# A change to a kernel

A Trainium2 kernel in Tile for eight cores. Each change is traced through the code before it is run; then its result is given, and at the end why.

## The inputs

From the reference program:

~~~python
D_MODEL = 1024
BATCH = 1
SEQ = 2048
DEPTH = 1
PLE_DIM = 256
MIX_WIDTH = D_MODEL
HEAD_DIM = 64
ATT_WIDTH = MIX_WIDTH // 2
N_ATT_HEADS = ATT_WIDTH // HEAD_DIM
SG_WIDTH = MIX_WIDTH - ATT_WIDTH
N_SG_GROUPS = 8
SG_GROUP_DIM = SG_WIDTH // N_SG_GROUPS
CHUNK = 128
Q_BLOCK = 128
D_FF = 4 * D_MODEL
IN_PROJ_WIDTH = 3 * ATT_WIDTH + N_ATT_HEADS + 2 * SG_WIDTH
EPS = 1e-6
kernel_name = "hybrid_fox_gmlp_sandwich_ple"
_drawn_inputs = setup_float32
def setup_float32(seed: int = 0) -> dict:
    key = jax.random.key(0)
    ks = jax.random.split(key, 24)
    n = jax.random.normal
    f32 = jnp.float32
    def gain(k, shape):
        return 1.0 + 0.05 * n(k, shape, f32)
    x = n(ks[0], (BATCH, SEQ, D_MODEL), f32)
    p = n(ks[1], (DEPTH, BATCH, SEQ, PLE_DIM), f32)
    w_in = n(ks[2], (DEPTH, D_MODEL, IN_PROJ_WIDTH), f32) * D_MODEL ** -0.5
    f_bias = (jnp.linspace(1.0, 5.0, N_ATT_HEADS, dtype=f32)[None, :]
              + 0.1 * n(ks[3], (DEPTH, N_ATT_HEADS), f32))
    sg_ln_g = gain(ks[4], (DEPTH, SG_WIDTH))
    sg_ln_b = 0.02 * n(ks[5], (DEPTH, SG_WIDTH), f32)
    sg_w = n(ks[6], (DEPTH, N_SG_GROUPS, CHUNK, CHUNK), f32) * CHUNK ** -0.5
    sg_b = 1.0 + 0.02 * n(ks[7], (DEPTH, N_SG_GROUPS, CHUNK), f32)
    att_out_g = gain(ks[8], (DEPTH, ATT_WIDTH))
    sg_out_g = gain(ks[9], (DEPTH, SG_WIDTH))
    w_out = n(ks[10], (DEPTH, MIX_WIDTH, D_MODEL), f32) * MIX_WIDTH ** -0.5
    pre_mix_g = gain(ks[11], (DEPTH, D_MODEL))
    post_mix_g = gain(ks[12], (DEPTH, D_MODEL))
    pre_ffn_g = gain(ks[13], (DEPTH, D_MODEL))
    post_ffn_g = gain(ks[14], (DEPTH, D_MODEL))
    w_ff1 = n(ks[15], (DEPTH, D_MODEL, D_FF), f32) * D_MODEL ** -0.5
    w_ff2 = n(ks[16], (DEPTH, D_FF, D_MODEL), f32) * D_FF ** -0.5
    ple_w = n(ks[17], (DEPTH, PLE_DIM, D_MODEL), f32) * PLE_DIM ** -0.5
    ple_gate_w = n(ks[18], (DEPTH, D_MODEL, D_MODEL), f32) * D_MODEL ** -0.5
    ple_gate_b = 0.02 * n(ks[19], (DEPTH, D_MODEL), f32)
    return {"x": x, "p": p, "w_in": w_in, "f_bias": f_bias,
            "sg_ln_g": sg_ln_g, "sg_ln_b": sg_ln_b, "sg_w": sg_w, "sg_b": sg_b,
            "att_out_g": att_out_g, "sg_out_g": sg_out_g, "w_out": w_out,
            "pre_mix_g": pre_mix_g, "post_mix_g": post_mix_g,
            "pre_ffn_g": pre_ffn_g, "post_ffn_g": post_ffn_g,
            "w_ff1": w_ff1, "w_ff2": w_ff2,
            "ple_w": ple_w, "ple_gate_w": ple_gate_w, "ple_gate_b": ple_gate_b}
def setup_float32(seed=0):
    import zlib
    import numpy as np
    out = dict(_drawn_inputs(seed))
    spreads = {}
    factors = {'sg_ln_g': 25.573, 'sg_ln_b': 59.997, 'sg_b': 45.445, 'ple_gate_b': 29.08}
    for name, (base, spread) in spreads.items():
        noise = np.random.default_rng([zlib.crc32(name.encode()), seed]).standard_normal(out[name].shape)
        drawn = base * np.exp(spread * noise) if base else spread * noise
        out[name] = __import__('jax').numpy.asarray(drawn.astype(out[name].dtype))
    for name, factor in factors.items():
        out[name] = (out[name] * factor).astype(out[name].dtype)
    return out
def setup_inputs():
    return {k: jnp.asarray(v).astype(jnp.bfloat16) for k, v in setup_float32(0).items()}
~~~

## The kernel

This version passes the check below.

~~~python
import numpy as np
from concourse import bass, mybir
from concourse.libnrt import PhysicalAddress, get_dma_mask_from_physical, logical_to_physical_core_id
BF = mybir.dt.bfloat16
F32 = mybir.dt.float32
AF = mybir.ActivationFunctionType
ALU = mybir.AluOpType
AX = mybir.AxisListType
GROUP = [list(range(8))]
EPS = 1e-6
NORM_MAX = 192.0
DECAY_HI = 56.0
DECAY_LO = 25.0
def input_shard_spec():
    return {}
def kernel(tc, ins, outs):
    nc = tc.nc
    pool_cm = tc.sbuf_pool(name="sb", bufs=1)
    pool = pool_cm.__enter__()
    psum_cm = tc.psum_pool(name="ps", bufs=1)
    psum = psum_cm.__enter__()
    E = mybir.EngineType
    ms = tc.manual_schedule(engines={E.PE, E.Activation, E.SP, E.DVE, E.Pool})
    def T(name, shape, dt, off, bufs=1):
        return pool.tile(shape, dt, name=name, tag=name, offset=off, bufs=bufs)
    O_WOUT, O_FF1, O_GATE, O_PLEW, O_BC = 0, 16384, 81920, 98304, 102400
    O_MISC, O_X, O_PLEV, O_H, O_A, O_B = 110592, 115200, 119296, 123392, 131584, 172672
    wout = T("wout", [128, 8, 1024], BF, O_WOUT)
    wff1 = T("wff1", [128, 8, 4096], BF, O_FF1)
    plew = T("plew", [128, 2, 1024], BF, O_PLEW)
    pmg = T("pmg", [128, 1024], BF, O_BC)
    pfg = T("pfg", [128, 1024], BF, O_BC + 2048)
    gbb = T("gbb", [128, 1024], BF, O_BC + 4096)
    lng = T("lng", [128, 512], BF, O_BC + 6144)
    lnb = T("lnb", [128, 512], BF, O_BC + 7168)
    mo = [O_MISC]
    def M(name, shape, dt):
        n = int(np.prod(shape[1:])) * (2 if dt == BF else 4)
        n = (n + 31) // 32 * 32
        t = T(name, shape, dt, mo[0])
        mo[0] += n
        assert mo[0] <= O_X, mo[0]
        return t
    ident = M("ident", [128, 128], BF)
    tri = M("tri", [128, 128], F32)
    onesf = M("onesf", [128, 128], F32)
    halff = M("halff", [128, 128], F32)
    cols = M("cols", [128, 32], BF)
    fbias = M("fbias", [128, 8], BF)
    e0 = M("e0", [128, 128], BF)
    st = M("st", [128, 64], F32)
    p_t = M("p_t", [128, 2, 256], BF)
    pT = M("pT", [128, 2, 2, 128], BF)
    x = T("x", [128, 2, 1024], BF, O_X)
    plev = T("plev", [128, 2, 1024], BF, O_PLEV)
    aT = T("aT", [128, 8, 256], BF, O_H)
    qk_send = T("qk_send", [128, 8, 256], BF, O_H + 4096)
    w_in = T("w_in", [128, 8, 2568], BF, O_A)
    G = O_GATE
    vf_send_f = T("vf_send", [128, 8, 68], F32, G)
    vf_send = vf_send_f[:].bitcast(BF)
    u_t = T("u_t", [128, 2, 512], BF, G + 2176)
    vg_t = T("vg_t", [128, 2, 512], BF, G + 4224)
    sgw = T("sgw", [128, 8, 128], BF, G + 6272)
    sgwT = T("sgwT", [128, 8, 128], BF, G + 8320)
    ysg = T("ysg", [128, 2, 512], BF, G + 10368)
    ysT = T("ysT", [128, 4, 256], BF, G + 12416)
    gpre, gffn, sgb, gato, gsgo = (cols[:, 0:8], cols[:, 8:16], cols[:, 16:24], cols[:, 24:28], cols[:, 28:32])
    y_send = [T("y_send0", [128, 8, 64], BF, G + 14464), T("y_send1", [128, 8, 64], BF, G)]
    qk_all = T("qk_all", [128, 8, 256], BF, O_B)
    vf_all_f = T("vf_all", [128, 8, 68], F32, O_B + 4096)
    vf_all = vf_all_f[:].bitcast(BF)
    qk2 = T("qk2", [128, 8, 256], BF, O_B + 6272)
    W = T("W", [128, 16, 16], F32, O_B + 10368)
    y_rcv = [T("y_rcv0", [128, 8, 64], BF, O_B + 11392), T("y_rcv1", [128, 8, 64], BF, O_B + 12416)]
    O_V = O_B + 13440
    vps, vo = [], O_V
    for b in range(16):
        if b == 14:
            vo = O_A + 32768
        vps.append(T("vp%d" % b, [128, b + 1, 65], BF, vo))
        vo += ((b + 1) * 130 + 31) // 32 * 32
    NP = 5
    O_P = O_V + 14016
    O_AS = O_P + 2048 * NP
    aTn = T("aTn", [128, 8, 256], BF, O_P)
    ms.__enter__()
    pid = nc.scalar.partition_id()
    loads = []
    def after(d, other):
        tc.add_manual_dep(d.ins, other.ins.name,
                          mybir.DependencyInfo(mybir.DependencyClass.Sync, mybir.DependencyReason.DATA),
                          reason="pace")
    def load(out, in_, lag=2, hold=None):
        d = nc.sync.dma_start(out=out, in_=in_)
        if len(loads) >= lag:
            after(d, loads[-lag])
        if hold is not None:
            after(d, hold)
        loads.append(d)
        return d
    win_src = ins["w_in"][0].rearrange("(k p) c -> p k c", p=128)
    def load_win(c0, c1, k0=0, k1=8, lag=2):
        load(w_in[:, k0:k1, c0:c1], win_src[:, k0:k1, c0:c1], lag=lag)
    for t in range(2):
        nc.scalar.dma_start(out=x[:, t, :], in_=ins["x"][0, bass.ds(pid * 128 + t * 1024, 128), :])
    rows1 = T("rows1", [8, 128], BF, O_V + 6400)
    rows2 = T("rows2", [24, 128], BF, O_AS)
    nc.sync.dma_start(out=rows1[:], in_=ins["pre_mix_g"][0].rearrange("(k p) -> k p", p=128))
    load_win(1024, 1544, 0, 2)
    nc.sync.dma_start(out=fbias[:], in_=ins["f_bias"][0:1, :].broadcast_to([128, 8]))
    nc.sync.dma_start(out=rows2[0:8, :], in_=ins["pre_ffn_g"][0].rearrange("(k p) -> k p", p=128))
    nc.sync.dma_start(out=rows2[8:16, :], in_=ins["sg_b"][0])
    for k in (2, 4, 6):
        load_win(1024, 1544, k, k + 2, lag=9)
    nc.sync.dma_start(out=rows2[16:20, :], in_=ins["att_out_g"][0].rearrange("(k p) -> k p", p=128))
    nc.sync.dma_start(out=rows2[20:24, :], in_=ins["sg_out_g"][0].rearrange("(k p) -> k p", p=128))
    def load_half(c0):
        for k2 in range(2):
            load_win(c0, c0 + 512, 4 * k2, 4 * k2 + 4, lag=3)
    load_half(2056)
    load_win(0, 256, lag=3)
    load_win(512, 768, lag=3)
    for tl, nm, n in ((lng, "sg_ln_g", 512), (lnb, "sg_ln_b", 512)):
        nc.sync.dma_start(out=tl[:], in_=ins[nm][0:1, :].broadcast_to([128, n]))
    load_win(256, 512, lag=3)
    load_win(768, 1024, lag=3)
    nc.sync.dma_start(out=sgw[:], in_=ins["sg_w"][0].rearrange("g t s -> t g s"))
    load_half(1544)
    pid_s = nc.sync.partition_id()
    for t in range(2):
        nc.sync.dma_start(out=p_t[:, t, :], in_=ins["p"][0, 0, bass.ds(pid_s * 128 + t * 1024, 128), :])
    ff1_src = ins["w_ff1"][0].rearrange("(k p) c -> p k c", p=128)
    def load_rest(hold):
        wout_src = ins["w_out"][0].rearrange("(k p) c -> p k c", p=128)
        for c in (2, 3, 0, 1):
            load(wout[:, 2 * c:2 * c + 2, :], wout_src[:, 2 * c:2 * c + 2, :], hold=hold if c == 2 else None)
        load(pmg[:], ins["post_mix_g"][0:1, :].broadcast_to([128, 1024]))
        for c in range(16):
            load(wff1[:, :, c * 256:(c + 1) * 256], ff1_src[:, :, c * 256:(c + 1) * 256])
        load(plew[:], ins["ple_w"][0].rearrange("(k p) c -> p k c", p=128))
        for tl, nm, n in ((pfg, "post_ffn_g", 1024), (gbb, "ple_gate_b", 1024)):
            load(tl[:], ins[nm][0:1, :].broadcast_to([128, n]))
    nc.gpsimd.memset(ident[:], 0.0)
    nc.gpsimd.affine_select(out=ident[:], in_=ident[:], pattern=[[-1, 128]], compare_op=ALU.not_equal, fill=1.0, base=0, channel_multiplier=1)
    mhalf = st[:, 60:61]
    nc.gpsimd.memset(mhalf, -0.5)
    nc.gpsimd.memset(vf_send, 1.0)
    nc.gpsimd.memset(onesf[:], 1.0)
    def rstd(dst, src):
        nc.gpsimd.tensor_scalar(out=dst, in0=src, scalar1=EPS, scalar2=None, op0=ALU.add)
        nc.gpsimd.tensor_tensor(out=dst, in0=dst, in1=mhalf, op=ALU.pow)
    def sumsq(out, in_, n, acc):
        nc.vector.scalar_tensor_tensor(out=out, in0=in_, scalar=1.0 / n, in1=in_, op0=ALU.mult, op1=ALU.mult, accum_out=acc)
    def psg(name):
        return psum.tile([128, 512], F32, name=name, tag="g", bufs=2)
    def psgb(name, k):
        return psum.tile([128, k, 128], BF, name=name, tag="g", bufs=2)
    def psS(name):
        return psum.tile([128, 2, 512], F32, name=name, tag="S", bufs=2)
    junk0 = T("junk0", [128, 1024], BF, O_V + 4096)
    rx = st[:, 2:4]
    zz = T("zz", [128, 512], BF, O_V + 9216)
    blk = M("blk", [128, 2], BF)
    fg = M("fg", [128, 8], F32)
    fgi = M("fgi", [128, 2], mybir.dt.int32)
    nc.vector.memset(zz[:], 0.0)
    wm = psS("wm")
    def warm(n):
        for i in range(n):
            nc.tensor.matmul(wm[:, 0, :], zz[:, 0:128], zz[:], start=True, stop=True)
    warm(8)
    pr = psum.tile([128, 8], BF, name="pr", tag="acc0", bufs=1)
    nc.tensor.transpose(pr[:], rows1[:], ident[0:8, 0:8])
    nc.vector.tensor_copy(cols[:, 0:8], pr[:])
    for t in range(2):
        nc.scalar.activation(junk0[:], x[:, t, :], AF.Square, scale=1.0 / 32.0, accum_out=st[:, t:t + 1])
        rstd(rx[:, t:t + 1], st[:, t:t + 1])
        for k2 in range(2):
            pt = psgb("pt", 4)
            for k in range(4):
                kk = 4 * k2 + k
                nc.tensor.transpose(pt[:, k, :], x[:, t, kk * 128:(kk + 1) * 128], ident[:])
            nc.vector.tensor_tensor(out=aT[:, 4 * k2:4 * k2 + 4, t * 128:(t + 1) * 128], in0=pt[:],
                                    in1=gpre[:, 4 * k2:4 * k2 + 4].unsqueeze(2).broadcast_to([128, 4, 128]), op=ALU.mult)
            warm(2)
    nc.gpsimd.memset(halff[:], 1.0)
    nc.gpsimd.affine_select(out=halff[:], in_=halff[:], pattern=[[0, 128]], compare_op=ALU.is_ge, fill=0.0, base=31, channel_multiplier=-1)
    nc.gpsimd.affine_select(out=tri[:], in_=onesf[:], pattern=[[1, 128]], compare_op=ALU.is_ge, fill=0.0, base=0, channel_multiplier=-1)
    nc.gpsimd.memset(blk[:], 0.0)
    nc.gpsimd.memset(blk[0:64, 0:1], 1.0)
    nc.gpsimd.memset(blk[64:128, 1:2], 1.0)
    nc.gpsimd.memset(e0[:], 0.0)
    nc.gpsimd.memset(e0[0:1, :], 1.0)
    pf = psum.tile([128, 2, 8], F32, name="pf", tag="acc0", bufs=1)
    fl = st[:, 16:32].rearrange("p (t h) -> p t h", t=2)
    fe = st[:, 32:48].rearrange("p (t h) -> p t h", t=2)
    def v_proj(t):
        pv = psg("pv")
        for k in range(8):
            nc.tensor.matmul(pv[:], aT[:, k, t * 128:(t + 1) * 128], w_in[:, k, 1024:1536], start=k == 0, stop=k == 7)
        return pv
    def v_evict(t, pv):
        nc.vector.tensor_scalar(out=vf_send[:, :, t * 66:t * 66 + 64], in0=pv[:].rearrange("p (h d) -> p h d", h=8),
                                scalar1=rx[:, t:t + 1], scalar2=None, op0=ALU.mult)
    rbc = T("rbc", [128, 256], F32, O_V + 7168)
    prb = psum.tile([128, 256], F32, name="prb", tag="acc1", bufs=1)
    dgs = [T("dg%d" % t, [128, 128], F32, O_V + 8192 + 512 * t) for t in range(2)]
    pv0 = v_proj(0)
    for t in range(2):
        for k in range(8):
            nc.tensor.matmul(pf[:, t, :], aT[:, k, t * 128:(t + 1) * 128], w_in[:, k, 1536:1544], start=k == 0, stop=k == 7)
    pv1 = v_proj(1)
    for t in range(2):
        nc.vector.tensor_scalar(out=dgs[t][:], in0=ident[:], scalar1=rx[:, t:t + 1], scalar2=None, op0=ALU.mult)
    v_evict(0, pv0)
    for t in range(2):
        nc.vector.scalar_tensor_tensor(out=fl[:, t, :], in0=pf[:, t, :], scalar=rx[:, t:t + 1], in1=fbias[:], op0=ALU.mult, op1=ALU.add)
    nc.vector.scalar_tensor_tensor(out=fe, in0=fl, scalar=-1.0, in1=fl, op0=ALU.mult, op1=ALU.max)
    nc.scalar.activation(fe, fe, AF.Exp, scale=-1.0)
    nc.scalar.activation(fe, fe, AF.Ln, bias=1.0)
    v_evict(1, pv1)
    for t in range(2):
        nc.tensor.matmul(prb[:, t * 128:(t + 1) * 128], onesf[:], dgs[t][:], start=True, stop=True)
    nc.vector.tensor_copy(rbc[:], prb[:])
    lfs = vf_send_f[:, :, 66:68]
    nc.vector.scalar_tensor_tensor(out=lfs.rearrange("p h t -> p t h"), in0=fl, scalar=0.0, in1=fe, op0=ALU.min, op1=ALU.subtract)
    with tc.collective(replica_groups=GROUP, shared_outs=[vf_all_f[:]], sems=1, stream="vf") as cc:
        (recv,) = cc.sems
        cc.remote_dma_broadcast_einops(vf_all_f[:], vf_send_f[:], remote_sem=recv, rearrange="R p S t -> S p R t")
        cc.wait_inc(recv, 16, acquire=[vf_all_f[:]])
    for k2 in range(4):
        nc.vector.tensor_tensor(out=aTn[:, 2 * k2:2 * k2 + 2, :], in0=aT[:, 2 * k2:2 * k2 + 2, :], in1=rbc[:].unsqueeze(1).broadcast_to([128, 2, 256]), op=ALU.mult)
    def sg_weights():
        pr2 = psum.tile([128, 24], BF, name="pr2", tag="acc1", bufs=1)
        nc.tensor.transpose(pr2[:], rows2[:], ident[0:24, 0:24])
        nc.vector.tensor_copy(cols[:, 8:32], pr2[:])
        pw = psgb("pw", 8)
        for g in range(8):
            nc.tensor.transpose(pw[:, g, :], sgw[:, g, :], ident[:])
        nc.vector.tensor_copy(sgwT[:], pw[:])
    def sg_mask():
        nc.gpsimd.affine_select(out=sgw[:], in_=sgw[:], pattern=[[0, 8], [-1, 128]], compare_op=ALU.is_ge, fill=0.0, base=0, channel_multiplier=1)
    def uv(c, dst, t):
        pu = psg("pu")
        for k in range(8):
            nc.tensor.matmul(pu[:], aT[:, k, t * 128:(t + 1) * 128], w_in[:, k, c:c + 512], start=k == 0, stop=k == 7)
        act = nc.scalar.activation(dst[:, t, :], pu[:], AF.Gelu_apprx_tanh, scale=rx[:, t:t + 1])
        return act
    bsts = [M("bst%d" % t, [128, 8], F32) for t in range(2)]
    def ln_a(t):
        nc.vector.bn_stats(out=bsts[t][:, 0:6], in_=vg_t[:, t, :])
        nc.vector.bn_aggr(out=bsts[t][:, 6:8], in_=bsts[t][:, 0:6])
        rstd(bsts[t][:, 7:8], bsts[t][:, 7:8])
    def ln_b(t):
        bst = bsts[t]
        nc.vector.tensor_scalar(out=vg_t[:, t, :], in0=vg_t[:, t, :], scalar1=bst[:, 6:7], scalar2=bst[:, 7:8], op0=ALU.subtract, op1=ALU.mult)
        nc.vector.tensor_tensor(out=vg_t[:, t, :], in0=vg_t[:, t, :], in1=lng[:], op=ALU.mult)
        nc.vector.tensor_tensor(out=vg_t[:, t, :], in0=vg_t[:, t, :], in1=lnb[:], op=ALU.add)
    def sg_mix(t):
        pm = psg("pm")
        for g in range(8):
            nc.tensor.matmul(pm[:, g * 64:(g + 1) * 64], sgwT[:, g, :], vg_t[:, t, g * 64:(g + 1) * 64], start=True, stop=True)
        ys3 = ysg[:, t, :].rearrange("p (g d) -> p g d", g=8)
        nc.vector.tensor_tensor(out=ys3, in0=pm[:].rearrange("p (g d) -> p g d", g=8), in1=sgb.unsqueeze(2).broadcast_to([128, 8, 64]), op=ALU.add)
        nc.vector.tensor_tensor(out=ysg[:, t, :], in0=ysg[:, t, :], in1=u_t[:, t, :], op=ALU.mult)
    def sg_norm(t):
        sumsq(u_t[:, t, :], ysg[:, t, :], 512, st[:, 4 + t:5 + t])
        rstd(st[:, 6 + t:7 + t], st[:, 4 + t:5 + t])
    def sg_scale(t):
        nc.vector.tensor_scalar(out=ysg[:, t, :], in0=ysg[:, t, :], scalar1=st[:, 6 + t:7 + t], scalar2=None, op0=ALU.mult)
    pys = {}
    def sg_transpose_mm(t):
        pys[t] = psgb("py", 4)
        for k in range(4):
            nc.tensor.transpose(pys[t][:, k, :], ysg[:, t, k * 128:(k + 1) * 128], ident[:])
    def sg_transpose_ev(t):
        nc.vector.tensor_tensor(out=ysT[:, :, t * 128:(t + 1) * 128], in0=pys[t][:], in1=gsgo.unsqueeze(2).broadcast_to([128, 4, 128]), op=ALU.mult)
    def ple_t(t):
        pp = psgb("pp", 2)
        for k in range(2):
            nc.tensor.transpose(pp[:, k, :], p_t[:, t, k * 128:(k + 1) * 128], ident[:])
        nc.vector.tensor_copy(pT[:, t, :, :], pp[:])
    def ple_m(t, big):
        for n in range(2):
            for k in range(2):
                nc.tensor.matmul(big[n], pT[:, t, k, :], plew[:, k, n * 512:(n + 1) * 512], start=k == 0, stop=k == 1)
            nc.scalar.copy(plev[:, t, n * 512:(n + 1) * 512], big[n])
    def qk_proj():
        for mt in range(4):
            for w in range(2):
                pq = psg("pq")
                for k in range(8):
                    nc.tensor.matmul(pq[:, 0:256], w_in[:, k, w * 512 + mt * 128:w * 512 + mt * 128 + 128], aTn[:, k, :], start=k == 0, stop=k == 7)
                for hh in range(2):
                    hs = slice(hh * 64, hh * 64 + 64)
                    on_dve = hh == 1 if mt == 3 else w == 0 and mt != 2
                    eng = nc.vector.tensor_copy if on_dve else nc.scalar.copy
                    eng(qk_send[w * 64:w * 64 + 64, mt * 2 + hh, :], pq[hs, 0:256])
                yield mt, w
    cw = T("cw", [128, 5, 16], F32, O_AS + 1088)
    def cumulative():
        nc.vector.tensor_copy(cw[:, 0, :].rearrange("p (t r) -> p r t", t=2), vf_all_f[:, :, 66:68])
        pc = psum.tile([128, 3, 16], F32, name="pc", tag="acc0", bufs=1)
        for i, m in enumerate((tri, onesf, halff)):
            nc.tensor.matmul(pc[:, i, :], m[:], cw[:, 0, :], start=True, stop=True)
        nc.vector.tensor_copy(cw[:, 2:5, :], pc[:])
        nc.vector.tensor_tensor_scan(out=cw[:, 1, :], data0=cw[:, 3, :], data1=cw[:, 3, :], initial=0.0, op0=ALU.add, op1=ALU.bypass)
        nc.vector.tensor_tensor(out=cw[:, 1, :], in0=cw[:, 1, :], in1=cw[:, 3, :], op=ALU.subtract)
        nc.vector.tensor_tensor(out=cw[:, 2, :], in0=cw[:, 2, :], in1=cw[:, 1, :], op=ALU.add)
        nc.vector.tensor_tensor(out=cw[:, 4, :], in0=cw[:, 4, :], in1=cw[:, 1, :], op=ALU.add)
        nc.vector.tensor_tensor(out=W[:], in0=cw[:, 4, :].unsqueeze(2).broadcast_to([128, 16, 16]), in1=cw[:, 2, :].unsqueeze(1).broadcast_to([128, 16, 16]), op=ALU.subtract)
        nc.vector.tensor_scalar(out=W[:], in0=W[:], scalar1=DECAY_HI, scalar2=None, op0=ALU.min)
        dd, ok = cw[:, 0, :], cw[:, 1, :]
        nc.vector.tensor_tensor(out=dd, in0=cw[:, 2, :], in1=cw[:, 4, :], op=ALU.subtract)
        nc.vector.tensor_scalar(out=ok, in0=dd, scalar1=-DECAY_HI, scalar2=None, op0=ALU.is_ge)
        nc.vector.scalar_tensor_tensor(out=ok, in0=dd, scalar=DECAY_LO, in1=ok, op0=ALU.is_le, op1=ALU.mult)
        nc.vector.tensor_reduce(out=fg[:, 4:6], in_=ok.rearrange("p (t r) -> p t r", t=2), axis=AX.X, op=ALU.min)
    sq = T("sq", [128, 2, 8, 128], BF, O_P + 4096)
    sc = fg[:, 0:2]
    def flag_a(t):
        ts = slice(t * 128, (t + 1) * 128)
        if t == 0:
            nc.vector.tensor_tensor(out=sq[:, t, :, :], in0=qk_all[:, :, ts], in1=qk_all[:, :, ts], op=ALU.mult)
        else:
            nc.scalar.activation(sq[:, t, :, :], qk_all[:, :, ts], AF.Square)
    def flag_n(t):
        pn = psum.tile([128, 16], F32, name="pn", tag="acc0", bufs=1) if t == 0 else psg("pn")
        for r in range(8):
            nc.tensor.matmul(pn[:, 2 * r:2 * r + 2], sq[:, t, r, :], blk[:], start=True, stop=True)
        return pn
    def flag_b(t, pn):
        nc.vector.tensor_reduce(out=fg[:, 2:3], in_=pn[:, 0:16], axis=AX.X, op=ALU.max)
        nc.vector.scalar_tensor_tensor(out=fg[:, 3:4], in0=fg[:, 2:3], scalar=NORM_MAX, in1=fg[:, 4 + t:5 + t], op0=ALU.is_le, op1=ALU.mult)
    def flag_k(t):
        pk = psum.tile([128, 1], F32, name="pk", tag="acc1", bufs=1) if t == 0 else psg("pk")
        nc.tensor.matmul(pk[:, 0:1], onesf[:], fg[:, 3:4], start=True, stop=True)
        return pk
    def flag_c(t, pk):
        if t == 0:
            nc.vector.tensor_scalar(out=sc[:, 0:1], in0=pk[:, 0:1], scalar1=127.5, scalar2=0.125, op0=ALU.is_ge, op1=ALU.mult)
        else:
            nc.vector.scalar_tensor_tensor(out=sc[:, 1:2], in0=pk[:, 0:1], scalar=127.5, in1=sc[:, 0:1], op0=ALU.is_ge, op1=ALU.mult)
            nc.vector.tensor_scalar(out=fgi[:], in0=sc, scalar1=8.0, scalar2=None, op0=ALU.mult)
    def make_vp(b):
        eng = nc.gpsimd if b % 2 else nc.vector
        for t in range(2):
            n = min(8, b + 1 - 8 * t)
            if n > 0:
                eng.tensor_tensor(out=vps[b][:, 8 * t:8 * t + n, :], in0=vf_all[:, 0:n, t * 66:t * 66 + 65],
                                  in1=W[:, b, 8 * t:8 * t + n].unsqueeze(2).broadcast_to([128, n, 65]), op=ALU.mult)
    uv(2056, vg_t, 0)
    ln_a(0)
    for mt_w in qk_proj():
        if mt_w == (1, 0):
            ln_b(0)
        if mt_w == (2, 0):
            cumulative()
        if mt_w == (3, 0):
            nc.scalar.activation(W[:], W[:], AF.Exp)
    with tc.collective(replica_groups=GROUP, shared_outs=[qk_all[:]], sems=1, stream="qk") as cc:
        (recv,) = cc.sems
        cc.remote_dma_broadcast_einops(qk_all[:], qk_send[:], remote_sem=recv, rearrange="R p S t -> S p R t")
        cc.wait_inc(recv, 16, acquire=[qk_all[:]])
    sg_mask()
    for b in (0, 1, 2, 3):
        make_vp(b)
    load_rest(uv(2056, vg_t, 1))
    ln_a(1)
    for b in (4, 5, 7):
        make_vp(b)
    uv(1544, u_t, 0)
    ln_b(1)
    qk_ev = qk_all[:].rearrange("p (r two) t -> p r two t", two=2)
    qk2_ev = qk2[:].rearrange("p (r two) t -> p r two t", two=2)
    qk3 = T("qk3", [128, 4, 128], BF, G)
    def raw_copies():
        nc.vector.tensor_copy(qk3[64:128, :, :], qk_all[0:64, 0:4, 0:128])
        nc.vector.tensor_copy(qk3[0:64, 0:2, :], qk_ev[64:128, 0:2, 0, 0:128])
    def qk_copies(t):
        ts = slice(t * 128, (t + 1) * 128)
        kw = dict(scalar2=8.0, op0=ALU.mult, op1=ALU.mult)
        hi, lo = sc[64:128, t:t + 1], sc[0:64, t:t + 1]
        nc.vector.tensor_scalar(out=qk2[64:128, :, ts], in0=qk_all[0:64, :, ts], scalar1=lo, **kw)
        nc.vector.tensor_scalar(out=qk2_ev[0:64, :, 0, ts], in0=qk_ev[64:128, :, 0, ts], scalar1=hi, **kw)
        if t == 1:
            nc.vector.tensor_scalar(out=qk2_ev[0:64, :, 1, 0:128], in0=qk_ev[64:128, :, 0, 0:128], scalar1=hi, **kw)
    def warm2(n):
        w2 = psg("w2")
        for i in range(n):
            nc.tensor.matmul(w2[:], ident[:], w_in[:, i % 4, 1544:2056], start=True, stop=True)
    groups = {}
    def scores(g, pr_):
        th = g // 2
        kb0 = 2 * pr_
        t, r = kb0 // 8, kb0 % 8
        q0 = 4 * g if kb0 < 4 * g + 2 else 4 * g + 2
        nq = 4 * g + 4 - q0
        rq = q0 % 8
        S = psS("S")
        tsl = slice(t * 128, (t + 1) * 128)
        qsl = slice(th * 128, (th + 1) * 128)
        if g == 0:
            k_even, q_up = qk3[0:64, pr_, :], qk3[64:128, 4 - nq:4, :]
        else:
            k_even, q_up = qk2[0:64, r + (1 if th == 1 and t == 0 else 0), tsl], qk2[64:128, rq:rq + nq, qsl]
        nc.tensor.matmul(S[:, 0, 0:nq * 128], k_even, qk_all[0:64, rq:rq + nq, qsl], start=True, stop=True)
        nc.tensor.matmul(S[:, 1, 0:nq * 128], qk_all[64:128, r + 1, tsl], q_up, start=True, stop=True)
        return g, pr_, S, kb0, q0, nq
    def probs(g, pr_, S, kb0, q0, nq):
        P = T("P", [128, 2, 512], BF, O_P, bufs=NP)
        nc.scalar.activation(P[:, :, 0:nq * 128], S[:, :, 0:nq * 128], AF.Exp, scale=sc[:, 0:1] if g == 0 else 0.125)
        for i in range(2):
            kb = kb0 + i
            if kb >= q0:
                o = (kb - q0) * 128
                nc.gpsimd.affine_select(out=P[:, i, o:o + 128], in_=P[:, i, o:o + 128], pattern=[[1, 128]], compare_op=ALU.is_ge, fill=0.0, base=0, channel_multiplier=-1)
        return g, pr_, P, kb0, q0
    def av(g, pr_, P, kb0, q0):
        if pr_ == 0:
            groups[g] = [psum.tile([128, 512], F32, name="acc%d" % i, tag="acc%d" % i, bufs=1) for i in range(2)]
        acc = groups[g]
        for i in range(2):
            kb = kb0 + i
            for b in range(max(q0, kb), 4 * g + 4):
                o = (b - q0) * 128
                for hf in range(2):
                    ps_ = slice(64 * hf, 64 * hf + 64)
                    nc.tensor.matmul(acc[hf][:, (b - 4 * g) * 65:(b - 4 * g) * 65 + 65], P[ps_, i, o:o + 128], vps[b][ps_, kb, :],
                                     start=(kb == 0 and b == 4 * g), stop=(kb == 4 * g + 3), skip_group_check=True)
        if g < 2 and pr_ != 2 * g + 1:
            nc.tensor.matmul(acc[0][:, 260:512], ident[:], wout[:, 4, 0:252], start=False, stop=True, skip_group_check=True)
        if pr_ == 2 * g + 1:
            asum = asums[g] = T("asum%d" % g, [128, 4, 65], F32, O_AS)
            nc.vector.tensor_copy(asum[:], acc[0][:, 0:260].rearrange("p (b d) -> p b d", b=4))
            nc.vector.tensor_tensor(out=asum[:], in0=asum[:], in1=acc[1][:, 0:260].rearrange("p (b d) -> p b d", b=4), op=ALU.add)
    asums = {}
    def y_out(g):
        asum = asums[g]
        rec = T("rec%d" % g, [128, 4], F32, O_AS + 1056)
        nc.vector.tensor_scalar(out=rec[:], in0=asum[:, :, 64], scalar1=1e-37, scalar2=None, op0=ALU.max)
        nc.vector.reciprocal(rec[:], rec[:])
        ys = y_send[g // 2]
        nc.vector.tensor_tensor(out=ys[:, (4 * g) % 8:(4 * g) % 8 + 4, :], in0=asum[:, :, 0:64], in1=rec[:].unsqueeze(2).broadcast_to([128, 4, 64]), op=ALU.mult)
    h = T("h", [128, 2, 1024], BF, O_H)
    cT = [T("cT0", [128, 8, 128], BF, O_H + 4096), T("cT1", [128, 8, 128], BF, O_H + 6144)]
    rh2 = st[:, 8:10]
    flags = {}
    def read_flags():
        for th in range(2):
            flags[th] = nc.values_load(fgi[0:1, th:th + 1], min_val=0, max_val=1, skip_runtime_bounds_check_because="a 0/1 flag")
    def exact(th, o_diag, o_tmp):
        nk = 8 * th + 8
        with tc.If(flags[th] < 1):
            sfx = str(th)
            offs = [o_tmp]
            def tmp(name, shape, dt):
                t_ = T(name + sfx, shape, dt, offs[0])
                offs[0] += int(np.prod(shape[1:])) * (2 if dt == BF else 4)
                return t_
            cd = T("cd" + sfx, [128, nk, 128], F32, o_diag)
            strip = tmp("strip", [128, 15, 128], BF)
            mk = tmp("mk", [128, 8, 128], BF)
            px = tmp("px", [128, 512], BF)
            pxT = tmp("pxT", [128, 4, 128], BF)
            qb = tmp("qb", [128, 128], BF)
            ax = tmp("ax", [128, 64], F32)
            mx = tmp("mx", [128, 16], F32)
            nc.vector.tensor_scalar(out=mx[:], in0=cw[:, 2, :], scalar1=-8.0, scalar2=None, op0=ALU.mult)
            nc.vector.tensor_tensor(out=cd[:], in0=ident[:].unsqueeze(1).broadcast_to([128, nk, 128]),
                                    in1=mx[:, 0:nk].unsqueeze(2).broadcast_to([128, nk, 128]), op=ALU.mult)
            nc.vector.memset(strip[:, 0:7, :], 0.0)
            nc.vector.memset(strip[:, 7:15, :], -1.0e30)
            nc.gpsimd.affine_select(out=strip[:, 7, :], in_=strip[:, 7, :], pattern=[[1, 128]], compare_op=ALU.is_gt, fill=0.0, base=0, channel_multiplier=-1)
            with tc.For_i(0, 8) as i:
                nc.vector.tensor_copy(qb[64:128, :], qk_all[0:64, bass.ds(i, 1), th * 128:(th + 1) * 128].rearrange("p a b -> p (a b)"))
                nc.vector.tensor_copy(mk[:], strip[:, bass.ds(7 - i, 8), :])
                def scores(c):
                    ps = psum.tile([128, 512], F32, name="sx", tag="acc0", bufs=1)
                    kb = 4 * c
                    nc.tensor.matmul(ps[:], qb[64:128, :], qk_all[64:128, kb % 8:kb % 8 + 4, (kb // 8) * 128:(kb // 8 + 1) * 128], start=True, stop=False)
                    if kb >= 8 * th:
                        nc.tensor.matmul(ps[:], ident[:], mk[:, kb - 8 * th:kb - 8 * th + 4, :], start=False, stop=False)
                    nc.tensor.matmul(ps[:], onesf[:], cd[:, kb:kb + 4, :], start=False, stop=True)
                    return ps
                for c in range(nk // 4):
                    nc.vector.tensor_reduce(out=mx[:, c:c + 1], in_=scores(c)[:], axis=AX.X, op=ALU.max)
                nc.vector.tensor_reduce(out=mx[:, 4:5], in_=mx[:, 0:nk // 4], axis=AX.X, op=ALU.max)
                nc.vector.tensor_scalar(out=mx[:, 4:5], in0=mx[:, 4:5], scalar1=-0.125, scalar2=None, op0=ALU.mult)
                for c in range(nk // 4):
                    ps = scores(c)
                    nc.scalar.activation(px[:], ps[:], AF.Exp, scale=0.125, bias=mx[:, 4:5], accum_out=mx[:, 8 + c:9 + c])
                    pt = psum.tile([128, 4, 128], BF, name="ptx", tag="acc1", bufs=1)
                    for j in range(4):
                        nc.tensor.transpose(pt[:, j, :], px[:, j * 128:(j + 1) * 128], ident[:])
                    nc.vector.tensor_copy(pxT[:], pt[:])
                    pa = psum.tile([128, 512], F32, name="pax", tag="acc0", bufs=1)
                    for j in range(4):
                        kb = 4 * c + j
                        nc.tensor.matmul(pa[:, 0:64], pxT[:, j, :], vf_all[:, kb % 8, (kb // 8) * 66:(kb // 8) * 66 + 64], start=j == 0, stop=j == 3)
                    if c == 0:
                        nc.vector.tensor_copy(ax[:], pa[:, 0:64])
                    else:
                        nc.vector.tensor_tensor(out=ax[:], in0=ax[:], in1=pa[:, 0:64], op=ALU.add)
                nc.vector.tensor_reduce(out=mx[:, 5:6], in_=mx[:, 8:8 + nk // 4], axis=AX.X, op=ALU.add)
                nc.vector.reciprocal(mx[:, 5:6], mx[:, 5:6])
                nc.vector.tensor_scalar(out=y_send[th][:, bass.ds(i, 1), :].rearrange("p a b -> p (a b)"), in0=ax[:], scalar1=mx[:, 5:6], scalar2=None, op0=ALU.mult)
    def y_exchange(t):
        with tc.collective(replica_groups=GROUP, shared_outs=[y_rcv[t][:]], sems=1, stream="y%d" % t) as cc:
            (recv,) = cc.sems
            cc.remote_dma_broadcast_einops(y_rcv[t][:], y_send[t][:], remote_sem=recv, rearrange="R p S d -> S p R d")
            cc.wait_inc(recv, 16, acquire=[y_rcv[t][:]])
    class OutProj:
        def __init__(self, t, alloc_po, alloc_t):
            self.t, self.alloc_po, self.alloc_t = t, alloc_po, alloc_t
            sfx = str(t)
            self.tt = T("tt" + sfx, [128, 1024], BF, G + 2176)
            self.jk = T("jk" + sfx, [128, 1024], BF, G + 6272 - 2048 * t)
            self.yn = T("yn" + sfx, [128, 512], BF, G + 10368)
            self.yT = T("yT" + sfx, [128, 4, 128], BF, G + 11392)
            self.s = T("sp" + sfx, [128, 8], F32, O_AS + 1408 + 32 * t)
            self.po = {}
        def pre(self, n, k0=0, k1=4):
            t = self.t
            if k0 == 0:
                self.po[n] = self.alloc_po(n)
            for k in range(k0, k1):
                nc.tensor.matmul(self.po[n], ysT[:, k, t * 128:(t + 1) * 128], wout[:, 4 + k, n * 512:(n + 1) * 512], start=k == 0, stop=False)
        def norm_y(self):
            s = self.s
            yr = y_rcv[self.t][:].rearrange("p r d -> p (r d)")
            sumsq(self.jk[:, 0:512], yr, 512, s[:, 0:1])
            rstd(s[:, 1:2], s[:, 0:1])
        def scale_y(self):
            s = self.s
            yr = y_rcv[self.t][:].rearrange("p r d -> p (r d)")
            nc.vector.tensor_scalar(out=self.yn[:], in0=yr, scalar1=s[:, 1:2], scalar2=None, op0=ALU.mult)
        def trans_y(self):
            py = self.alloc_t(-1)
            for k in range(4):
                nc.tensor.transpose(py[:, k, :], self.yn[:, k * 128:(k + 1) * 128], ident[:])
            nc.vector.tensor_tensor(out=self.yT[:], in0=py[:], in1=gato.unsqueeze(2).broadcast_to([128, 4, 128]), op=ALU.mult)
        def post(self, n, k0=0, k1=4):
            for k in range(k0, k1):
                nc.tensor.matmul(self.po[n], self.yT[:, k, :], wout[:, k, n * 512:(n + 1) * 512], start=False, stop=k == 3)
            if k1 < 4:
                return
            nc.scalar.activation(self.jk[:, n * 512:(n + 1) * 512], self.po[n], AF.Square, scale=1.0 / 32.0, accum_out=self.s[:, 2 + n:3 + n])
        def resid(self):
            s, t = self.s, self.t
            nc.vector.tensor_tensor(out=s[:, 4:5], in0=s[:, 2:3], in1=s[:, 3:4], op=ALU.add)
            rstd(s[:, 4:5], s[:, 4:5])
            for n in range(2):
                sl = slice(n * 512, (n + 1) * 512)
                nc.vector.scalar_tensor_tensor(out=self.tt[:, sl], in0=self.po[n], scalar=s[:, 4:5], in1=pmg[:, sl], op0=ALU.mult, op1=ALU.mult)
                nc.vector.tensor_tensor(out=h[:, t, sl], in0=self.tt[:, sl], in1=x[:, t, sl], op=ALU.add)
        def trans_h(self, n):
            pt = self.alloc_t(n)
            for k in range(4):
                nc.tensor.transpose(pt[:, k, :], h[:, self.t, n * 512 + k * 128:n * 512 + (k + 1) * 128], ident[:])
            nc.vector.tensor_tensor(out=cT[self.t][:, 4 * n:4 * n + 4, :], in0=pt[:], in1=gffn[:, 4 * n:4 * n + 4].unsqueeze(2).broadcast_to([128, 4, 128]), op=ALU.mult)
        def scale_h(self):
            s, r = self.s, rh2[:, self.t:self.t + 1]
            nc.scalar.activation(self.jk[:], h[:, self.t, :], AF.Square, scale=1.0 / 32.0, accum_out=s[:, 5:6])
            nc.vector.tensor_scalar(out=r, in0=s[:, 5:6], scalar1=EPS, scalar2=None, op0=ALU.add)
            nc.vector.tensor_tensor(out=rm2[:, self.t:self.t + 1], in0=r, in1=r, op=ALU.mult)
            nc.vector.reciprocal(r, r)
            nc.vector.tensor_scalar(out=rsc[:, self.t:self.t + 1], in0=r, scalar1=1.0 / 32.0, scalar2=None, op0=ALU.mult)
    rsc = st[:, 10:12]
    rm2 = st[:, 12:14]
    def acc_t(name, i):
        return psum.tile([128, 4, 128], BF, name=name, tag="acc%d" % i, bufs=1)
    wff2a = T("wff2a", [128, 16, 1024], BF, O_A)
    ff2_src = ins["w_ff2"][0].rearrange("(k p) c -> p k c", p=128)
    for c in range(8):
        load(wff2a[:, 2 * c:2 * c + 2, :], ff2_src[:, 2 * c:2 * c + 2, :])
    pairs = [(g, i) for g in range(4) for i in range(2 * g + 2)]
    prev = None
    op0 = OutProj(0, lambda n: psg("po")[:], lambda n: acc_t("py0", 0) if n < 0 else psgb("pt", 4))
    VF = lambda b: (lambda: make_vp(b))
    fl1 = []
    after_s = {
        1: [VF(11), lambda: qk_copies(1)],
        2: [lambda: sg_transpose_mm(0)],
        3: [lambda: sg_transpose_ev(0), lambda: sg_transpose_mm(1)],
        4: [VF(13)],
        5: [lambda: y_out(0), VF(8), lambda: sg_transpose_ev(1), lambda: op0.pre(0)],
        6: [VF(10)],
        7: [read_flags],
        9: [lambda: op0.pre(1, 2, 4), lambda: exact(0, O_H, G + 1024), lambda: y_exchange(0), VF(12), VF(14)],
        11: [op0.norm_y],
        12: [VF(15), op0.scale_y],
        15: [op0.trans_y, lambda: y_out(2)],
        17: [lambda: op0.post(0)],
        18: [lambda: op0.post(1), op0.resid],
    }
    after_av = {
        8: [lambda: y_out(1), lambda: op0.pre(1, 0, 2)],
    }
    avs = {3: [0], 4: [1], 6: [2, 3], 7: [4], 8: [5], 10: [6, 7], 11: [8], 12: [9], 13: [10], 14: [11],
           16: [12], 17: [13], 18: [14], 19: [15, 16], 20: [17, 18], 21: [19]}
    flag_a(1)
    uv(1544, u_t, 1)
    flag_a(0)
    raw_copies()
    sg_weights()
    pn0 = flag_n(0)
    first = [scores(*pairs[n]) for n in range(2)]
    flag_b(0, pn0)
    pk0 = flag_k(0)
    flag_c(0, pk0)
    qk_copies(0)
    fl1.append(flag_n(1))
    flag_b(1, fl1[0])
    fl1.append(flag_k(1))
    sg_mix(0)
    sg_norm(0)
    make_vp(6)
    make_vp(9)
    flag_c(1, fl1[1])
    sg_mix(1)
    sg_norm(1)
    sg_scale(0)
    sg_scale(1)
    done = []
    for n in range(22):
        if n < 20:
            done.append(probs(*(first[n] if n < 2 else scores(*pairs[n]))))
        for f in after_s.get(n, ()):
            f()
        for m in avs.get(n, ()):
            av(*done[m])
        for f in after_av.get(n, ()):
            f()
    op0.trans_h(0)
    op0.trans_h(1)
    y_out(3)
    exact(1, O_P, O_V)
    y_exchange(1)
    op1 = OutProj(1, lambda n: psS("po1")[:, 0, :], lambda n: acc_t("pt1", abs(n)))
    op1.pre(0)
    hT = [T("hT0", [128, 32, 128], BF, O_A + 32768), T("hT1", [128, 32, 128], BF, O_WOUT)]
    def ff1(t):
        for f4 in range(8):
            pf1 = psg("pf1")
            for f in range(4):
                for k in range(8):
                    c = (f4 * 4 + f) * 128
                    nc.tensor.matmul(pf1[:, f * 128:(f + 1) * 128], wff1[:, k, c:c + 128], cT[t][:, k, :], start=k == 0, stop=k == 7)
            rl = T("rl%d" % t, [128, 512], BF, O_B + 33024 + 2048 * t, bufs=2)
            nc.scalar.activation(rl[:], pf1[:], AF.Relu)
            nc.vector.tensor_tensor(out=hT[t][:, f4 * 4:f4 * 4 + 4, :].rearrange("p a b -> p (a b)"), in0=rl[:], in1=rl[:], op=ALU.mult)
            yield f4
    for i in ff1(0):
        if i == 0:
            op1.pre(1)
        if i == 1:
            op1.norm_y()
        if i == 2:
            op1.scale_y()
            op0.scale_h()
        if i == 3:
            op1.trans_y()
        if i == 4:
            op1.post(0)
            op1.post(1)
            op1.resid()
        if i == 6:
            op1.trans_h(0)
            op1.trans_h(1)
            op1.scale_h()
    for i in ff1(1):
        if i == 3:
            ple_t(0)
            ple_t(1)
        if i == 4:
            ple_m(0, [psS("pl")[:, 0, :] for n in range(2)])
    wff2b = T("wff2b", [128, 16, 1024], BF, O_B)
    for c in range(8):
        load(wff2b[:, 2 * c:2 * c + 2, :], ff2_src[:, 16 + 2 * c:18 + 2 * c, :])
    gate = T("gate", [128, 8, 1024], BF, O_GATE)
    gate_src = ins["ple_gate_w"][0].rearrange("(k p) c -> p k c", p=128)
    for c in range(4):
        load(gate[:, 2 * c:2 * c + 2, :], gate_src[:, 2 * c:2 * c + 2, :])
    F = O_FF1
    rcv = T("rcv", [128, 2, 8, 1024], BF, F)
    gT = [T("gT0", [128, 8, 128], BF, F + 32768), T("gT1", [128, 8, 128], BF, F + 34816)]
    ob = [T("ob0", [128, 1024], BF, F + 36864), T("ob1", [128, 1024], BF, F + 38912)]
    hbt = [T("hb%d" % t, [128, 1024], BF, F + 41216 + 6144 + 8192 * t) for t in range(2)]
    sfs = [T("sf%d" % t, [128, 8], F32, F + 40960 + 32 * t) for t in range(2)]
    jks = [T("jf%d" % t, [128, 1024], BF, F + 41216 + 8192 * t) for t in range(2)]
    tfs = [T("tf%d" % t, [128, 1024], BF, F + 41216 + 2048 + 8192 * t) for t in range(2)]
    def ff2_mm(t, n, pf2):
        for k in range(32):
            w = wff2a[:, k, n * 512:(n + 1) * 512] if k < 16 else wff2b[:, k - 16, n * 512:(n + 1) * 512]
            nc.tensor.matmul(pf2, hT[t][:, k, :], w, start=k == 0, stop=k == 31)
        s = sfs[t]
        nc.scalar.activation(jks[t][:, n * 512:(n + 1) * 512], pf2, AF.Square, scale=rsc[:, t:t + 1], accum_out=s[:, n:n + 1])
        if n == 0:
            nc.gpsimd.tensor_scalar(out=s[:, 0:1], in0=s[:, 0:1], scalar1=EPS, scalar2=None, op0=ALU.add)
    def ff2_post(t, pf2):
        s, tt, hb = sfs[t], tfs[t], hbt[t]
        nc.gpsimd.tensor_scalar(out=s[:, 2:3], in0=s[:, 1:2], scalar1=s[:, 0:1], scalar2=rm2[:, t:t + 1], op0=ALU.add, op1=ALU.mult)
        nc.gpsimd.tensor_tensor(out=s[:, 2:3], in0=s[:, 2:3], in1=mhalf, op=ALU.pow)
        for n in range(2):
            sl = slice(n * 512, (n + 1) * 512)
            nc.vector.scalar_tensor_tensor(out=tt[:, sl], in0=pf2[n], scalar=s[:, 2:3], in1=pfg[:, sl], op0=ALU.mult, op1=ALU.mult)
            nc.vector.tensor_tensor(out=hb[:, sl], in0=tt[:, sl], in1=h[:, t, sl], op=ALU.add)
    def gate_tr(t, before=None):
        for n in range(2):
            if before:
                before(n)
            pt = acc_t("ptg", n)
            for k in range(4):
                nc.tensor.transpose(pt[:, k, :], hbt[t][:, (4 * n + k) * 128:(4 * n + k + 1) * 128], ident[:])
            nc.scalar.copy(gT[t][:, 4 * n:4 * n + 4, :], pt[:])
    def gate_bias(pg, c0, c1):
        nc.tensor.matmul(pg, e0[:], gbb[:, c0:c1], start=True, stop=False)
    def gate_mm(t, pg, c0, c1):
        for k in range(8):
            nc.tensor.matmul(pg, gT[t][:, k, :], gate[:, k, c0:c1], start=False, stop=k == 7)
    def gate_out(t, pg, c0, c1):
        sg = T("sg%d" % c0, [128, 512], BF, F + 57728 + (c0 // 256) * 1024)[:, 0:c1 - c0]
        nc.scalar.activation(sg, pg, AF.Sigmoid)
        nc.vector.tensor_tensor(out=sg, in0=sg, in1=plev[:, t, c0:c1], op=ALU.mult)
        nc.vector.tensor_tensor(out=ob[t][:, c0:c1], in0=sg, in1=hbt[t][:, c0:c1], op=ALU.add)
    def gather(cc, pieces):
        for arm in tc.SwitchCoreId([E.Pool, E.SP], n=256):
            me = arm.logical % 8
            phys = [logical_to_physical_core_id((arm.logical - me + r) % 128, arm.node_id_4, trn_type="TRN2") for r in range(8)]
            dst = phys[0]
            if me == 0:
                total = sum(bin(get_dma_mask_from_physical(phys[r], dst)).count("1") for r in range(1, 8))
                cc.wait_entry_barrier(synchronizes=[rcv[:, t, :, c0:c1] for _, t, c0, c1 in pieces])
            else:
                pa = PhysicalAddress.from_phys(dst, node_id=arm.node_id_4)
            for sem, t, c0, c1 in pieces:
                src = ob[t][:, c0:c1]
                land = rcv[:, t, :, c0:c1]
                if me == 0:
                    orow = outs[0][0, t * 1024:(t + 1) * 1024, c0:c1].rearrange("(r p) c -> p r c", r=8)
                    nc.sync.dma_start(out=orow[:, 0, :], in_=src)
                    cc.wait_inc(sem, total, acquire=[land])
                    nc.sync.dma_start(out=orow[:, 1:8, :], in_=land[:, 1:8, :])
                else:
                    cc.remote_dma(land[:, me, :], src, remote_sem=sem, pid=pa.pnc, routing_id=pa.rid,
                                  dma_engine_mask=get_dma_mask_from_physical(phys[me], dst))
    with tc.collective(replica_groups=GROUP, shared_outs=[rcv[:]], sems=6, stream="out") as cc:
        pf2_0 = [psum.tile([128, 512], F32, name="pf2", tag="acc%d" % n, bufs=1)[:] for n in range(2)]
        pf2_1 = [psS("pf2")[:, 0, :] for n in range(2)]
        ff2_mm(0, 0, pf2_0[0])
        ff2_mm(0, 1, pf2_0[1])
        ff2_post(0, pf2_0)
        ff2_mm(1, 0, pf2_1[0])
        gate_tr(0)
        for c0, c1 in ((0, 512), (512, 768)):
            pg = psg("pg")[:, 0:c1 - c0]
            gate_bias(pg, c0, c1)
            gate_mm(0, pg, c0, c1)
            gate_out(0, pg, c0, c1)
        gather(cc, [(cc.sems[0], 0, 0, 768)])
        ff2_mm(1, 1, pf2_1[1])
        ff2_post(1, pf2_1)
        pg = psg("pg")[:, 0:256]
        gate_bias(pg, 768, 1024)
        gate_mm(0, pg, 768, 1024)
        ple_m(1, [psum.tile([128, 512], F32, name="pl", tag="acc%d" % n, bufs=1)[:] for n in range(2)])
        gate_out(0, pg, 768, 1024)
        gather(cc, [(cc.sems[1], 0, 768, 1024)])
        pg1 = [(psg("pg") if q < 2 else psS("pg")[:, 0, :])[:, 0:256] for q in range(4)]
        def before(q):
            for i in range(6 - q):
                nc.tensor.matmul(pg1[q], ident[:], gbb[:, 0:256], start=True, stop=True)
            gate_bias(pg1[q], q * 256, q * 256 + 256)
        gate_tr(1, before)
        for q in range(4):
            if q >= 2:
                gate_bias(pg1[q], q * 256, q * 256 + 256)
            gate_mm(1, pg1[q], q * 256, q * 256 + 256)
            gate_out(1, pg1[q], q * 256, q * 256 + 256)
        gather(cc, [(cc.sems[2 + q], 1, q * 256, q * 256 + 256) for q in range(4)])
    ms.__exit__(None, None, None)
    psum_cm.__exit__(None, None, None)
    pool_cm.__exit__(None, None, None)
~~~

## The check

Each version is built for the chip and then run in the instruction-level simulator with its race detector on. The run must end, and the outputs must be finite and agree with the reference within bounds. A version can fail by a data race, a semaphore race, a deadlock, NaN or inf, wrong values, a read of memory that it has not written, or a refusal by the build. The simulator fills memory that was never written with NaN and refuses most reads of bytes that still belong to an earlier tile. Tile gives a tile its slot at its first write; tiles of one tag take their slots in the order in which the code first writes them, while other ready work may be reordered; a deadlock over slots is found when the kernel is built. The race detector takes semaphore waits and drains, with what follows from them, as order. Queue order serves between TensorE's matmuls and transposes, except in the row-tile case below; on another engine it does not order a compute instruction's write after an earlier compute instruction's read, whatever the distance. It also counts as data races, when nothing orders them, two engines on one PSUM bank and 32-partition quadrant, reads included; two matmuls from different row tiles of one tiling mode into one bank and quadrant; and two Pool instructions in which different Q7 cores both read or both write the same 16 partitions, the cores being counted from each operand's start partition. A wait on an engine's compute instruction covers its earlier compute instructions. Most reads of SBUF or PSUM bytes last written under another tensor's name are refused, padding included.

## Change 1, to the kernel above

~~~diff
--- before.py
+++ after.py
@@ -580,24 +580,27 @@
     VF = lambda b: (lambda: make_vp(b))
     fl1 = []
     after_s = {
-        1: [VF(11), lambda: qk_copies(1)],
-        2: [lambda: sg_transpose_mm(0)],
-        3: [lambda: sg_transpose_ev(0), lambda: sg_transpose_mm(1)],
-        4: [VF(13)],
-        5: [lambda: y_out(0), VF(8), lambda: sg_transpose_ev(1), lambda: op0.pre(0)],
-        6: [VF(10)],
-        7: [read_flags],
-        9: [lambda: op0.pre(1, 2, 4), lambda: exact(0, O_H, G + 1024), lambda: y_exchange(0), VF(12), VF(14)],
+        2: [lambda: fl1.append(flag_k(1)), lambda: sg_mix(0)],
+        3: [lambda: flag_c(1, fl1[1]), lambda: sg_mix(1), lambda: sg_norm(0)],
+        4: [lambda: qk_copies(1), lambda: sg_norm(1), lambda: sg_scale(0), lambda: sg_scale(1), lambda: y_out(0)],
+        5: [lambda: sg_transpose_mm(0), VF(8), read_flags],
+        6: [lambda: sg_transpose_ev(0), lambda: sg_transpose_mm(1), VF(10), VF(13)],
+        7: [lambda: sg_transpose_ev(1), lambda: op0.pre(0)],
+        8: [lambda: op0.pre(1, 0, 2), lambda: exact(0, O_H, G + 1024), lambda: y_exchange(0)],
+        9: [lambda: op0.pre(1, 2, 4), VF(12), VF(14)],
+        10: [VF(15)],
         11: [op0.norm_y],
-        12: [VF(15), op0.scale_y],
-        15: [op0.trans_y, lambda: y_out(2)],
-        17: [lambda: op0.post(0)],
+        12: [op0.scale_y],
+        14: [op0.trans_y],
+        15: [lambda: y_out(2)],
+        16: [lambda: op0.post(0, 0, 2)],
+        17: [lambda: op0.post(0, 2, 4)],
         18: [lambda: op0.post(1), op0.resid],
     }
     after_av = {
-        8: [lambda: y_out(1), lambda: op0.pre(1, 0, 2)],
+        7: [lambda: y_out(1)],
     }
-    avs = {3: [0], 4: [1], 6: [2, 3], 7: [4], 8: [5], 10: [6, 7], 11: [8], 12: [9], 13: [10], 14: [11],
+    avs = {2: [0], 3: [1], 5: [2, 3], 6: [4], 7: [5], 9: [6], 10: [7], 11: [8], 12: [9], 13: [10], 14: [11],
            16: [12], 17: [13], 18: [14], 19: [15, 16], 20: [17, 18], 21: [19]}
     flag_a(1)
     uv(1544, u_t, 1)
@@ -610,18 +613,11 @@
     pk0 = flag_k(0)
     flag_c(0, pk0)
     qk_copies(0)
+    make_vp(9)
+    make_vp(11)
+    make_vp(6)
     fl1.append(flag_n(1))
     flag_b(1, fl1[0])
-    fl1.append(flag_k(1))
-    sg_mix(0)
-    sg_norm(0)
-    make_vp(6)
-    make_vp(9)
-    flag_c(1, fl1[1])
-    sg_mix(1)
-    sg_norm(1)
-    sg_scale(0)
-    sg_scale(1)
     done = []
     for n in range(22):
         if n < 20:
~~~

### Trace

**Step 1. The diff, hunk by hunk.**
- `after_s` is rewritten. The entries touch PSUM tags `g` (pk, pm, py, po), `acc0` (py0 through `trans_y`, sx through `exact`) and `acc1` (ptx through `exact`), and in SBUF, among others, `qk2`, `ysg`, `ysT`, `vps`, `fgi` and `y_send`.
- `after_av` moves `y_out(1)` from trip 8 to 7; `op0.pre(1, 0, 2)` goes into `after_s[8]`.
- `avs` starts av(0) at trip 2 and runs one trip earlier up to av(7); from trip 11 on it is unchanged.
- `op0.trans_y` moves from trip 15 to 14; `op0.post(0)` is split over trips 16 and 17.
- Before the loop, vp 9, 11 and 6 are built there. `flag_k(1)`, `flag_c(1)`, both `sg_mix`, `sg_norm` and `sg_scale` move into the loop.

**Step 2. The order inside one trip.** The loop runs `probs(...scores...)`, then `for f in after_s.get(n, ())`, then `for m in avs.get(n, ())`, then `after_av`. Within trip n, every `after_s` entry is therefore written before any av of that trip. `pairs` gives g=0: 0–1, g=1: 2–5, g=2: 6–11, g=3: 12–19.

**Step 3. Flags.** Is `sc[:, 1:2]` written before use? `flag_k(1)` is at trip 2, `flag_c(1, fl1[1])` at 3, `qk_copies(1)` at 4 and `read_flags` at 5. `fl1` holds [pn, pk] in that order, so index 1 is pk. The `fgi` write is inside `flag_c(1)`, before the load. Order holds.

**Step 4. qk2.** Which scores read the half that `qk_copies(1)` writes? At trip 2, pair 2 has g=1, so th=0, kb0=0 and t=0: `k_even` is `qk2[0:64, 0, 0:128]` and `q_up` is `qk2[64:128, 4:8, 0:128]`, both from `qk_copies(0)`. Trip 5 (g=1, kb0=6) is also t=0. The first th=1 read is pair 6 at trip 6, where `r + 1` needs the odd-slot copies. `qk_copies(1)` at trip 4 has written them.

**Step 5. vps.** av(0) at trip 2 needs b=0..3, built before the loop. av(2) at trip 5 needs 4..7: 4, 5, 7 are early and 6 is in the third hunk. av(6) at trip 9 needs 8..11: 9 and 11 before the loop, 8 at trip 5, 10 at trip 6. av(12) at trip 16 needs 12..15: 13 at 6, 12 and 14 at 9, 15 at 10. All are written first. Each index is still built exactly once.

**Step 6. Tag `g`, two slots.** The sequence is pn(1), pk(1), pm(0), pm(1), py(0), py(1), po0, po1.
- pm(0) at trip 2 takes pn's slot, which `flag_b(1, fl1[0])` finished reading before the loop.
- pm(1) at trip 3 follows the `sg_mix(0)` add, and `flag_c(1, fl1[1])`, which reads pk, stands before it in the same list.
- py(0) at trip 5 follows the `sg_mix(0)` add. py(1) at trip 6 follows the `sg_mix(1)` add.
- po0 at trip 7 takes py(0)'s slot, evacuated at trip 6. po1 at trip 8 takes py(1)'s, evacuated at trip 7 by `sg_transpose_ev(1)`.
- From there po0 and po1 hold both slots until `op0.resid` at trip 18. No other `g` allocation is listed for trips 9 to 18, since `trans_y` calls `alloc_t(-1)`, which picks `acc_t("py0", 0)`.

Tag `g` has no cycle.

**Step 7. Group 0, group 1 and `exact(0)` on acc0/acc1.** av(0) and av(1) run at trips 2 and 3, after pn0 and pk0 were read. Group 1 opens with av(2) at trip 5 and closes with av(5) at trip 7. `exact(0)` at trip 8 takes `sx` (acc0) and `ptx` (acc1) when group 1 has been summed, and trip 8 has no av. Group 2 opens at trip 9. `y_out(1)` in `after_av[7]` precedes `exact(0)`, which overwrites `y_send[0]` only afterwards. Its scratch from G + 1024 covers u_t, vg_t and sgw, last used in `sg_norm` at trip 4 and the mixes at trip 3. Those moves are coherent.

**Step 8. asum.** asum0 is written in av(1) at trip 3 and read by `y_out(0)` at trip 4. asum1, at the same O_AS, is written in av(5) at trip 7, later than that read. `y_out(2)` at trip 15 follows av(11) at trip 14. The order is sound.

**Step 9. `trans_y` at trip 14.** Who holds acc0 then?
- Group 2 allocates `groups[2]` at av(6), trip 9: `tag="acc%d" % i, bufs=1`. It is filled by av(7) at 10, av(8) at 11, av(9) at 12, av(10) at 13 and av(11) at 14.
- Only av(11), with `pr_ == 2 * g + 1` (5 == 5), runs `nc.vector.tensor_copy(asum[:], acc[0][...])`, the last read of acc0.
- By step 2, trip 14 issues `op0.trans_y` first and av(11) after it.
- `trans_y` writes `py[:, k, :]` by PE transposes into a new tile of tag `acc0` with one slot. That first write needs group 2's acc[0] released, and the release needs av(11)'s matmuls and the DVE copy.
- Those matmuls stand behind the transposes on the same TensorE queue, and the copy stands behind the `yT` multiply on VectorE. `ms = tc.manual_schedule(engines={E.PE, ...})` names both engines, so the written order is the queue order.

The old table had `trans_y` at trip 15, between av(11) at 14 and av(12) at 16, which is the one gap where acc0 is free. The new place falls before the gap.

**Step 10. Could a reorder save it?** av(11) would have to pass the waiting transposes on TensorE. The PSUM page of the Trainium skill says that MATMULs start and complete in program order, so the chip does not let it pass. Only the builder's schedule could, and all five engines are under the manual schedule; its implementation is not printed. The cycle is transposes → release of acc[0] → av(11) → transposes.

**Step 11. Remaining places.** The split `post(0, 0, 2)` and `post(0, 2, 4)` returns early on `k1 < 4` and sets stop at k=3, so it is a plain split. `pre(1, 2, 4)` after `exact(0)` continues an open sum in `g`, a bank that `exact` does not use.

**Step 12. Weighing.** One fault stands out: the acc0 slot is requested by py0 while group 2's accumulator still has its closing accesses ahead in the same queues. It does not depend on timing or on data, and a slot cycle is met when the kernel is built, before any run. The other moves keep their producers ahead of their readers. The forecast is a deadlock over the `acc0` slot. What could overturn it is a builder that moves av(11) ahead of the transposes.

Verdict before the run: it deadlocks (chance of passing: 6 in 100).

### Result

The version deadlocked.

~~~text
concourse.bass_interp.DeadlockException: Deadlock detected!
Tile py0_1019 (needed by I-1020, InstMatmult from kernel.py::541) is waiting for a slot of tag 'acc0' of pool 'ps' (bufs=1); all of that tag's slots are held by acc0_904.
If the tiles on a line above must be live at the same time, raise bufs= for their tag or give some of them another tag.
Core 0, ins I-1021, InstMatmult from kernel.py::541 deadlocked waiting for instruction I-1020, InstMatmult from kernel.py::541 to start in instruction I-1021
Core 0, ins I-1022, InstMatmult from kernel.py::541 deadlocked waiting for instruction I-1020, InstMatmult from kernel.py::541 to start in instruction I-1022
Core 0, ins I-1024, InstTensorTensor from kernel.py::542 deadlocked waiting for instruction I-1022, InstMatmult from kernel.py::541 to complete in instruction I-1024
Core 0, ins I-1024, InstTensorTensor from kernel.py::542 deadlocked waiting for instruction I-1021, InstMatmult from kernel.py::541 to complete in instruction I-1024
Core 0, ins I-1024, InstTensorTensor from kernel.py::542 deadlocked waiting for instruction I-1020, Inst
~~~

## Trying a fix

Step 9 found this fault. `py0_1019` is the `trans_y` tile and `acc0_904` is group 2's accumulator. Line 541 with I-1020 to I-1022 is three of the four transposes, and line 542 with I-1024 is the `yT` multiply. The transposes must follow av(11), which `after_av[14]` gives while keeping trip 14.

~~~diff
--- before.py
+++ after.py
@@ -592,5 +592,4 @@
         11: [op0.norm_y],
         12: [op0.scale_y],
-        14: [op0.trans_y],
         15: [lambda: y_out(2)],
         16: [lambda: op0.post(0, 0, 2)],
@@ -600,4 +599,5 @@
     after_av = {
         7: [lambda: y_out(1)],
+        14: [op0.trans_y],
     }
     avs = {2: [0], 3: [1], 5: [2, 3], 6: [4], 7: [5], 9: [6], 10: [7], 11: [8], 12: [9], 13: [10], 14: [11],
~~~

At the end of trip 14, av(11)'s matmuls, copy and add precede `trans_y`, so `acc0` can be released. `py0` is read before av(12) opens group 3 at trip 16, and `yT` precedes `op0.post(0, 0, 2)`. The two `g` slots and five `P` slots show no second cycle. What remains is a race or bad value among the other moved calls that the build error hid. A pass is likely. Chance of passing: 90 in 100.

The patched version passed the check.

The run confirms that placing `trans_y` after av(11) removes the build deadlock and that the other moves pass this check; the patched version was not run on a chip. The patch cures the fault for the check and keeps trip 14. It gives up only the place of `trans_y` ahead of av(11). The start of `after_s[15]`, before `y_out(2)`, would also mend it. "Must follow av(11)" holds with `py` in `acc0` and `scale_y` in trip 12.

## Why change 1 failed

The rule is the one stated with the check: tiles of one tag are first written in code order, and a slot deadlock is found at build. The first write of a new tile of a tag with `bufs=1` therefore waits for the last access of the tile that holds the slot, and none of the holder's remaining accesses may stand behind that write in a queue, or behind what waits on it. Before the change, `op0.trans_y` stood in trip 15, after av(11) in trip 14 and before av(12) opened group 3 in trip 16.

On a chip. The build stops while the instructions are being ordered, so no program exists and nothing reaches a chip.

The trace in hindsight. The forecast was right, and by the real cause. Step 9 decided it.

Step 1 says that `avs` "runs one trip earlier up to av(7)". Only av(0) to av(6) move earlier; av(7) stays in trip 10, in both tables. Nothing later used that wording, and step 9 places av(7) at 10 correctly. Step 5 puts `make_vp(6)` in "the third hunk"; the diff has two, and the call is in the second, before the loop, so its conclusion stands.

Step 7 is wrong about `sgw`: its last read is in `sg_weights`, before the loop. The mixes read `sgwT`, part of which the scratch of `exact(0)` also covers. The last mix is in trip 3, before `exact(0)` in trip 8, so the conclusion stands. Step 9 calls the old place of `trans_y` the one gap where acc0 is free; that holds only between `scale_y` in trip 12 and `op0.post(0)` in trip 17, since acc0 is also free between av(5) and av(6), where `exact(0)` uses it.

Step 10 left open whether the builder might move av(11) ahead, on unprinted code; the result settles that it does not. The vp and flag checks recount correctly, the conclusion of the `g`-slot check stands, and the pass of the patched version, with the same other moves, is consistent with them.

To carry over. When a table of deferred calls is shifted by trips, list the holders of each tag's slots at each trip. Where a new tile finds them all held, check that the accesses which would free a slot do not stand behind its first write, in the same queue or through what waits on it, counting the order inside one trip too.
